# A change to a kernel

A Trainium2 kernel in raw Bass. Each change is traced through the code before it is run; then its result is given, and at the end why.

## The inputs

From the reference program:

~~~python
D_MODEL = 1024
BATCH = 1
SEQ = 512
DEPTH = 2
N_EVEN = (DEPTH + 1) // 2
N_ODD = DEPTH // 2
M_WIDTH = D_MODEL // 2
M_HEADS = 4
M_HEAD_DIM = M_WIDTH // M_HEADS
M_CONV = 4
QKV_BLOCK = 4
M_CHUNK = 64
S_WIDTH = D_MODEL // 2
S_GROUP = 16
S_GROUPS = S_WIDTH // S_GROUP
S_STATE = 64
DT_MIN = 1e-3
DT_MAX = 1e-1
IN_EVEN = 2 * M_WIDTH + S_WIDTH
MIX_EVEN = M_WIDTH + S_WIDTH
H_EXPAND = 128
H_HEADS = D_MODEL // H_EXPAND
H_WIDTH = H_HEADS * H_EXPAND
H_CHUNK = 64
IN_ODD = 4 * H_WIDTH
D_FF = -(-8 * D_MODEL // (3 * 256)) * 256
EPS = 1e-6
GRID_W = 64
CHUNK = 128
Q_BLOCK = 128
N_HEADS = 8
N_KV_HEADS = 2
HEAD_DIM = 64
GQA_GROUP = N_HEADS // N_KV_HEADS
ATTN_WIDTH = N_HEADS * HEAD_DIM
KV_WIDTH = N_KV_HEADS * HEAD_DIM
SG_HEADS = 8
SG_HEAD_DIM = 64
SG_WIDTH = SG_HEADS * SG_HEAD_DIM
MIX_WIDTH = ATTN_WIDTH + SG_WIDTH
IN_WIDTH = ATTN_WIDTH + 2 * KV_WIDTH + 2 * SG_WIDTH
D_FF_2 = 2816
CONV_W = 3
ROPE_THETA = 10000.0
_drawn_inputs = setup_inputs
def setup_inputs(seed=0):
    out = dict(first_inputs(seed))
    for name, value in second_inputs(seed + 1).items():
        if name != "x":
            out[name + "_2"] = value
    return out
def setup_inputs(seed=0):
    import zlib
    import numpy as np
    out = dict(_drawn_inputs(seed))
    spreads = {}
    factors = {'ab_conv_b': 3.871,
     'ab_a_re': 8.0,
     'ab_b_glu': 8.0,
     'c_lb_raw': 7.497,
     'q_norm_g_2': 7.096,
     'k_norm_g_2': 7.112,
     'sg_norm_g_2': 6.507,
     'sg_b_2': 3.343,
     'conv_b_2': 5.971}
    for name, (base, spread) in spreads.items():
        noise = np.random.default_rng([zlib.crc32(name.encode()), seed]).standard_normal(out[name].shape)
        drawn = base * np.exp(spread * noise) if base else spread * noise
        out[name] = __import__('jax').numpy.asarray(drawn.astype(out[name].dtype))
    for name, factor in factors.items():
        out[name] = (out[name] * factor).astype(out[name].dtype)
    return out
~~~

## The kernel

This version passes the check below. Parts that the changes do not touch are left out, as marked.

~~~python
from contextlib import ExitStack, contextmanager
import numpy as np
import concourse.bass as bass
from concourse import mybir
F32 = mybir.dt.float32
F32R = mybir.dt.float32r
ALU = mybir.AluOpType
ACT = mybir.ActivationFunctionType
AX = mybir.AxisListType
P = 128
SEQ = 512
D = 1024
KD = D // P
TT = SEQ // P
# ... lines 15 to 20 stand in the diff
SLAB_K = 8
DOWN = [8, 8, KF - 16]
M_HEADS = 4
GROUPS, GW, STATE = 32, 16, 64
STEP = 8
# ... lines 26 to 28 left out
HEAD = 64
# ... lines 30 to 38 left out
    at = 0
# ... lines 40 to 49 left out
def constants():
# ... lines 51 to 61 left out
    swap = (k[:, None] == (k[None, :] + HEAD) % P).astype(np.float32)
# ... lines 63 to 70 left out
    cos = np.cos(ang).astype(np.float32)
    sin = (np.sin(ang) * np.where(upper, 1, -1)[:, None]).astype(np.float32)
    partner = np.where(upper, k - 16, k + 16)
    turn = (k[:, None] == partner[None, :]).astype(np.float32)
# ... lines 75 to 77 left out
class Count:
    def __init__(self):
        self.seen, self.shift = {}, {}
    def __call__(self, sem, by=1):
        self.seen[sem.name] = self.seen.get(sem.name, 0) + by
# ... lines 83 to 85 left out
        return value if sem.name not in self.shift else self.shift[sem.name] + value
    @contextmanager
    def loop(self, eng, times, per):
        before = dict(self.seen)
# ... lines 90 to 92 left out
        self.shift = {}
        turn = {k: v - before.get(k, 0) for k, v in self.seen.items() if v != before.get(k, 0)}
# ... lines 95 to 98 left out
def program(nc, a, upto):
    ctx = ExitStack()
    with ctx:
# ... lines 102 to 109 left out
        def sem(name):
            return ctx.enter_context(nc.semaphore(name))
        w_raw = place("w_raw", [P, RING, SLAB_K, P])
        w_hi = place("w_hi", [P, RING, SLAB_K, P], F32R)
# ... lines 114 to 116 left out
        h_hi = place("h_hi", [P, KD, SEQ], F32R)
        h_lo = place("h_lo", [P, KD, SEQ], F32R)
# ... lines 119 to 124 left out
        shifted, ident, ones = lead[:, 0:2 * P], lead[:, P:2 * P], lead[:, 2 * P:3 * P]
# ... lines 126 to 131 left out
        swap = early[:, 1312:1440]
        sign = early[:, 1440:1441]
        eps = place("eps", [P, 1])
# ... lines 135 to 138 left out
        tmp = place("tmp", [P, 4, SEQ])
        small = place("small", [P, 256])
# ... lines 141 to 144 left out
        def m(name, shape, kb, dt=F32):
            assert M0 + 1024 * kb + 4 * int(np.prod(shape[1:])) <= M1, name
            return place(name, shape, dt, at=M0 + int(1024 * kb))
# ... lines 148 to 212 left out
        c_i = m("c_i", [P, SEQ], 84)
        c_o = m("c_o", [P, SEQ], 86)
        late = m("late", [P, 2 * SEQ + 2 * P], 0)
# ... lines 216 to 236 stand in the diff
        bank_free = [sem(f"bank{b}_free") for b in range(8)]
        raw_full = [sem(f"raw{s}_full") for s in range(RING)]
        hi_done = sem("hi_done")
        lo_done = sem("lo_done")
        slab_done = sem("slab_done")
        lead_in, x_in, early_in, rows_in = sem("lead_in"), sem("x_in"), sem("early_in"), sem("rows_in")
        s5_in_sem, lstm_in = sem("s5_in"), sem("lstm_in")
        x_turned, x_ready = sem("x_turned"), sem("x_ready")
        par_turned, par_ready = sem("par_turned"), sem("par_ready")
        eps_ready = sem("eps_ready")
        sq_ready, sum_ready, stat_ready, std_ready = (sem(k) for k in ("sq_ready", "sum_ready", "stat_ready", "std_ready"))
        inv_ready, scale_ready, pool_step = sem("inv_ready"), sem("scale_ready"), sem("pool_step")
        h_ready, hid_ready, evac_ready = sem("h_ready"), sem("hid_ready"), sem("evac_ready")
        act_for_dve, dve_for_act = sem("ffn_scalar_to_vector"), sem("ffn_vector_to_scalar")
        vector_step = sem("vector_step")
        scalar_step = sem("scalar_step")
# ... lines 253 to 259 stand in the diff
        def cols(w):
            return w.rearrange("(k p) n -> p k n", p=P)
        SIZE = {"ab_in": 12, "ab_glu": 4, "ab_out": 8, "ffn1": 44, "ffn2": 24, "c_in": 32, "c_out": 8,
# ... lines 263 to 269 left out
        def col(name, i=0):
            c = ROWS[name] + i
            return par[:, c:c + 1]
# ... lines 273 to 276 left out
        def _(sp):
# ... lines 278 to 294 left out
            def plain(w, tiles):
                w = cols(w)
                def turn(i):
# ... lines 298 to 300 left out
            def pairs(w, v, at):
                w, v = cols(w), cols(v)
                def turn(i):
# ... lines 304 to 307 left out
            def deep(w):
                w = cols(w)
                def turn(i):
# ... lines 311 to 324 left out
                plain(a["c_w_out"][0], 8)
            def ffn(i):
                pairs(a["ffn_w1"][i], a["ffn_w3"][i], 0)
# ... lines 328 to 334 stand in the diff
                pairs(a["w_up_2"][i], a["w_up_2"][i], D_FF)
                deep(a["w_down_2"][i])
            for part in [ab, lambda: ffn(0), c, lambda: ffn(1), lambda: gated(0), lambda: conv_ffn(0),
# ... lines 338 to 345 left out
        def _(pool):
# ... lines 347 to 394 left out
            def add_squares(sq):
                n(sq_ready, 1)
                for k in range(1, KD - 1):
# ... lines 398 to 400 left out
                    nc.gpsimd.tensor_tensor(sq_sum[:], sq[:, 0] if k == 1 else sq_sum[:], sq[:, k], ALU.add)\
                        .then_inc(pool_step if k < KD - 2 else sum_ready, 1)
# ... lines 403 to 417 left out
            for part, norms in enumerate(((sq_mix,), (sq_in, sq_ffn), (sq_in, sq_mix), (sq_in, sq_ffn), (sq_in,))):
# ... lines 419 to 421 left out
            for i in range(2):
                if upto <= 4 + 2 * i:
                    break
                if i:
                    add_squares(sq_ffn)
                pool.wait_ge(x_ready, 8 * (5 + 2 * i))
                pool.dma_start(late[:], a["late"]).then_inc(late_in, 16)
                pool.dma_start(sgw[:], a["sg_w_2"][i].rearrange("h p q -> p h q")).then_inc(late_in, 16)
                for h in range(8):
                    pool.dma_start(sgb[HEAD * (h % 2):HEAD * (h % 2) + HEAD, h // 2],
                                   a["sg_b_2"][i, h].partition_broadcast(HEAD)).then_inc(late_in, 16)
                pool.dma_start(sgn[:], a["sg_norm_g_2"][i].rearrange("h d -> (h d)").partition_broadcast(P))\
                    .then_inc(late_in, 16)
                n(sq_ready, 8)
# ... lines 436 to 438 left out
        def _(pe):
            n = Count()
            at = {"slab": 0, "bank": 0}
            def take(b):
                pe.wait_ge(bank_free[b], n(bank_free[b]))
                return bank[b]
            def product(hi, lo, slabs, tiles, last=None):
                for _ in range(tiles):
                    out = take(at["bank"] % RING)
                    kt = 0
                    for many in slabs:
                        s = at["slab"] % RING
                        pe.wait_ge(lo_done, n(lo_done))
                        for k in range(many):
                            if last and kt == sum(slabs) - 1:
                                pe.wait_ge(*last)
                            for w, v in ((w_hi, hi), (w_lo, hi), (w_hi, lo)):
                                mm = nc.tensor.matmul(out[:], w[:, s, k], v[:, kt],
                                                      start=(kt == 0 and w is w_hi and v is hi),
                                                      stop=(kt == sum(slabs) - 1 and v is lo))
                            kt += 1
                        mm.then_inc(slab_done, 1)
                        at["slab"] += 1
                    at["bank"] += 1
            def products(hi, lo, slabs, tiles, last=None):
                times = tiles // RING
                per = [(lo_done, RING * len(slabs))] + [(bank_free[b], 1) for b in range(RING)]
                if times == 1:
                    product(hi, lo, slabs, RING, last)
                    return
                with n.loop(pe, times, per):
# ... lines 470 to 487 stand in the diff
            def from_h(tiles):
                group(h_hi, h_lo)
                product(h_hi, h_lo, [KD], -(GROUP - tiles) % RING)
                if tiles - GROUP >= RING:
                    products(h_hi, h_lo, [KD], (tiles - GROUP) // RING * RING)
            def sums(squares, tiles):
                out = take(4)
                if tiles == KD:
                    pe.wait_ge(sum_ready, n(sum_ready))
                    n(sq_ready, KD - 1)
                    terms = [sq_sum[:], squares[:, KD - 1]]
                else:
                    terms = [squares[:, k] for k in range(tiles)]
                pe.wait_ge(sq_ready, n(sq_ready, 1 if tiles == KD else tiles))
                for t in range(TT):
                    for k, term in enumerate(terms):
                        mm = nc.tensor.matmul(out[:, t:t + 1], term[:, t * P:(t + 1) * P], ones[:, 0:1], start=(k == 0),
                                              stop=(k == len(terms) - 1))
                mm.then_inc(stat_ready, 1)
                out = take(5)
                pe.wait_ge(inv_ready, n(inv_ready))
                for t in range(TT):
                    mm = nc.tensor.matmul(out[:, t * P:(t + 1) * P], inv[:, t:t + 1].to_broadcast([P, P]), ident,
                                          start=True, stop=True)
                mm.then_inc(scale_ready, 1)
# ... lines 513 to 620 left out
                    nc.tensor.matmul(out[:], ones, lstm_t[:, 2], start=True, stop=True).then_inc(lstm["pe_to_vector"], 1)
                    out = take(3)
                    pe.wait_ge(lstm["scalar_to_pe"], n(lstm["scalar_to_pe"]))
                    nc.tensor.matmul(out[:], ones, lstm_t[:, 0], start=True, stop=True).then_inc(lstm["pe_to_scalar"], 1)
# ... lines 625 to 643 left out
            def c():
# ... lines 645 to 647 left out
                with n.loop(pe, C_HEADS, per):
# ... lines 649 to 662 left out
                    mm.then_inc(hgrn["pe_to_vector"], 1)
# ... lines 664 to 669 left out
                    mm.then_inc(hgrn["pe_to_vector"], 1)
                    out = take(2)
                    pe.wait_ge(hgrn["vector_to_pe"], n(hgrn["vector_to_pe"], 2))
# ... lines 673 to 681 left out
                    nc.tensor.matmul(out[:], ones, c_o[:], start=True, stop=True).then_inc(hgrn["pe_to_scalar"], 1)
                pe.wait_ge(h_ready, n(h_ready, C_HEADS))
                products(h_hi, h_lo, [8], 8)
# ... lines 685 to 757 stand in the diff
                down()
            for part in [ab, lambda: ffn(0), c, lambda: ffn(1), lambda: gated(0), lambda: conv_ffn(0),
                         lambda: gated(1), lambda: conv_ffn(1)][:upto]:
                part()
            pe.wait_ge(x_ready, KD * (1 + upto))
            for t in range(TT):
                for v in range(2):
                    out = take(4 + (2 * t + v) % 4)
                    for k in range(4):
                        mm = nc.tensor.transpose(out[:, k * P:(k + 1) * P], x[:, 4 * v + k, t * P:(t + 1) * P], ident)
                    mm.then_inc(out_turned, 1)
        @block.scalar
        def _(act):
            n = Count()
            at = {"split": 0, "bank": 0}
            def split():
                if at["split"] < N_SLABS:
                    s = at["split"] % RING
                    act.wait_ge(raw_full[s], n(raw_full[s], 16))
                    nc.scalar.activation(w_hi[:, s], w_raw[:, s], ACT.Copy).then_inc(hi_done, 1)
# ... lines 778 to 796 left out
            def squares(src, dst, wait=None):
                for k in range(src.shape[1]):
                    if wait is not None:
                        act.wait_ge(wait, n(wait))
                    nc.scalar.activation(dst[:, k], src[:, k], ACT.Square).then_inc(sq_ready, 1)
# ... lines 802 to 894 left out
            def ab():
# ... lines 896 to 899 left out
                for t in range(12):
                    slab()
                    b = turned_bank()
                    if t < 4:
                        ins = nc.scalar.activation(xm[:, t], bank[b][:], ACT.Copy)
                    elif t < 8:
                        ins = nc.scalar.activation(zs[:, t - 4], bank[b][:], ACT.Silu)
                    else:
                        ins = nc.scalar.activation(us[:, t - 8], bank[b][:].rearrange("p (c i) -> p i c", i=STEP), ACT.Copy)
# ... lines 909 to 925 left out
            def c():
# ... lines 927 to 941 left out
                with n.loop(act, C_HEADS, [(hgrn["vector_to_scalar"], 2), (hgrn["pe_to_scalar"], 4)]) as h:
                    nc.scalar.activation(c_i[:].unsqueeze(1), ic[:, bass.ds(h, 1)], ACT.Copy).then_inc(hgrn["scalar_to_pe"], 1)
                    act.wait_ge(hgrn["vector_to_scalar"], n(hgrn["vector_to_scalar"]))
                    nc.scalar.activation(c_f[:], c_f[:], ACT.Ln).then_inc(hgrn["scalar_to_vector"], 1)
                    act.wait_ge(hgrn["vector_to_scalar"], n(hgrn["vector_to_scalar"]))
                    nc.scalar.activation(c_e[:], c_b[:], ACT.Exp)
                    nc.scalar.activation(tmp[:, 0], c_d[:], ACT.Exp)
                    nc.scalar.activation(tmp[:, 1], c_d[:], ACT.Exp, scale=-1.0).then_inc(hgrn["scalar_to_vector"], 1)
                    act.wait_ge(hgrn["pe_to_scalar"], n(hgrn["pe_to_scalar"]))
                    nc.scalar.activation(c_it[:].rearrange("p t w -> p (t w)"), bank[4][:], ACT.Copy).then_inc(bank_free[4], 1)
                    act.wait_ge(hgrn["pe_to_scalar"], n(hgrn["pe_to_scalar"]))
                    nc.scalar.activation(c_kt[:].rearrange("p t w -> p (t w)"), bank[5][:], ACT.Copy).then_inc(bank_free[5], 1)
                    act.drain().then_inc(hgrn["scalar_to_pe"], 1)
                    act.wait_ge(hgrn["pe_to_scalar"], n(hgrn["pe_to_scalar"]))
                    nc.scalar.activation(c_o[:], bank[2][:], ACT.Square).then_inc(hgrn["scalar_to_pe"], 1)
                    act.wait_ge(hgrn["pe_to_scalar"], n(hgrn["pe_to_scalar"]))
                    nc.scalar.activation(tmp[:, 2], bank[3][:], ACT.Sqrt, bias=eps[:, 0:1], scale=1.0 / P)\
                        .then_inc(hgrn["scalar_to_vector"], 1)
                leave(y_mix, sq_mix, 1)
            def gated(i):
# ... lines 962 to 1016 stand in the diff
                load_root()
                def body(i):
                    for t in range(RING):
# ... lines 1020 to 1022 left out
                        if sq is not None:
                            act.wait_ge(x_ready, n(x_ready))
                        split()
                        if sq is not None:
                            k = bass.ds(i * RING + t, 1)
                            nc.scalar.activation(sq[:, k], x[:, k], ACT.Square).then_inc(sq_ready, 1)
                turns(2, RING * slabs, body, [(x_ready, RING)] if sq is not None else [])
                at["bank"] += KD
            def conv_ffn(i):
# ... lines 1032 to 1034 left out
                def body(j):
                    for p in range(2):
                        for v in range(2):
                            slab()
                            k = j * 2 + (p + v * KF + base)
                            nc.scalar.activation(tmp[:, 2 * p + v], bank[(first + 2 * p + v) % RING][:], ACT.Identity,
                                                 scale=col_at("up_conv", k + 2 * KF), bias=col_at("up_conv", k + 6 * KF))\
# ... lines 1042 to 1056 left out
        def _(dve):
# ... lines 1058 to 1076 left out
            def step(ins):
                ins.then_inc(vector_step, 1)
                n(vector_step)
            def settle(s=vector_step):
                dve.wait_ge(s, n.now(s))
            def own(ins, s):
                ins.then_inc(s, 1)
                n(s)
            def flag(s):
                dve.drain().then_inc(s, 1)
            def tt(out, x0, x1, op):
                step(nc.vector.tensor_tensor(out, x0, x1, op))
# ... lines 1089 to 1107 left out
            def normal_h(src, gain, k0=0):
                inverse()
                for k in range(0, src.shape[1], 2):
                    ts_ = [tmp[:, (k + j) % 4] for j in range(2)]
                    for j in range(2):
                        stt(ts_[j], src[:, k + j], col(gain[0], gain[1] + k + j), bank[5][:], ALU.mult, ALU.mult)
                    settle()
                    parts_of_h(ts_, k0 + k)
                flag(bank_free[5])
# ... lines 1117 to 1127 left out
            def only_split(slabs):
                for _ in range(slabs):
                    split()
                    n(slab_done)
# ... lines 1132 to 1136 left out
            def s5_prepare():
# ... lines 1138 to 1167 left out
                nc.vector.tensor_scalar(v[5], v[5], PI_IN, -PI_IN, ALU.min, ALU.max).then_inc(prep["vector_to_scalar"], 1)
# ... lines 1169 to 1209 left out
                for m_ in (1, 2, 4):
# ... lines 1211 to 1214 left out
                    a_, b_ = slice(1, m_ + 1), slice(m_ + 1, 2 * m_ + 1)
# ... lines 1216 to 1233 left out
                nc.vector.tensor_tensor(s5_q[:], s5_q[:], s5_big[:], ALU.add).then_inc(prep["vector_to_pe"], 1)
# ... lines 1235 to 1240 left out
                nc.vector.tensor_tensor(s5_out[:], s5_out[:], s5_big[:], ALU.subtract).then_inc(prep["vector_to_scalar"], 1)
# ... lines 1242 to 1433 left out
            def c():
# ... lines 1435 to 1466 left out
                with n.loop(dve, C_HEADS, per) as h:
# ... lines 1468 to 1509 left out
                    ts(h_hi[:, k], tmp[:, 0:1], 1.0, None, ALU.mult, None)
                    settle()
                    own(nc.vector.tensor_tensor(h_lo[:, k], tmp[:, 0:1], h_hi[:, k].bitcast(F32), ALU.subtract), h_ready)
                    settle(h_ready)
                leave(1)
# ... lines 1515 to 1589 stand in the diff
                def body(i):
                    for t in range(RING):
                        only_split(slabs - 1)
# ... lines 1593 to 1595 left out
                        own(nc.vector.tensor_tensor(x[:, k], x[:, k], bank[b][:].unsqueeze(1), ALU.add), x_ready)
# ... lines 1597 to 1599 left out
                at["bank"] += KD
            def conv_ffn(i):
# ... lines 1602 to 1604 left out
                def body(j):
                    for p in range(2):
                        only_split(2)
                        for v in range(2):
# ... lines 1609 to 1614 left out
                            ins = nc.vector.scalar_tensor_tensor(c_[:, 0:SEQ - 1], bank[b][:, 1:SEQ],
# ... lines 1616 to 1682 left out
~~~

## The check

Each version is built for the chip and then run in the instruction-level simulator with its race detector on. The run must end, and the outputs must be finite and agree with the reference within bounds. A version can fail by a data race, a semaphore race, a deadlock, NaN or inf, wrong values, a read of memory that it has not written, or a refusal by the build. The simulator fills memory that was never written with NaN and refuses most reads of bytes that still belong to an earlier tile.

## Change 1, to the kernel above

~~~diff
--- before.py
+++ after.py
@@ -15,6 +15,9 @@
 D_FF = 2816
 KF = D_FF // P
 EPS = 1e-6
+UNITS = 8 * TT
+MIX_AT = (8, 12, 16, 20)
+IN_ORDER = [4, 5, 0, 1, 2, 3, 10, 11, 12, 13, 6, 7, 8, 9]
 RING = 4
 AHEAD = 4
 GROUP = 3
@@ -216,21 +219,29 @@
         cos, sin = late[:, 0:SEQ], late[:, SEQ:2 * SEQ]
         turn, halves = late[:, 2 * SEQ:2 * SEQ + P], late[:, 2 * SEQ + P:2 * SEQ + 2 * P]
         qa = m("qa", [P, 5, SEQ], 6)
-        k_swap = m("k_swap", [P, SEQ], 84)
         va = m("va", [P, SEQ], 16)
         ua = m("ua", [P, 4, SEQ], 18)
         vva = m("vva", [P, 4, SEQ], 26)
         v_tok = m("v_tok", [P, TT, P], 34)
         vv_tok = m("vv_tok", [P, TT, SEQ], 36)
         sgw = m("sgw", [P, 8, P], 44)
+        mixed = m("mixed", [P, SEQ], 44)
         sgw_t = m("sgw_t", [P, 8, P], 48)
         sgb = m("sgb", [P, 4, P], 52)
         sgn = m("sgn", [P, SEQ], 54)
-        prob = m("prob", [P, 2, SEQ], 56)
-        prob_t = m("prob_t", [P, TT, SEQ], 60)
-        oa = m("oa", [P, 4, SEQ], 68)
-        g_t = m("g_t", [P, 4, SEQ], 76)
-        g_small = small[:, 64:128]
+        k_pad = m("k_pad", [P, 4, SEQ], 56)
+        prob = tmp
+        prob_t = [m("prob_t0", [P, TT, SEQ], 64), m("prob_t1", [P, TT, SEQ], 26)]
+        qk_sq = m("qk_sq", [P, 5, SEQ], 72)
+        oa = m("oa", [P, 4, SEQ], 72)
+        oa_sq = m("oa_sq", [P, 4, SEQ], 80)
+        ua_sq = m("ua_sq", [P, 4, SEQ], 36)
+        head_dev = small[:, 64:64 + 40]
+        gate_dev = small[:, 104:104 + 32]
+        top_score = small[:, 136:140]
+        shift = small[:, 140:144]
+        total = small[:, 144:148]
+        share = small[:, 148:152]
         bank = [ctx.enter_context(nc.psum_tensor(f"bank{b}", [P, 512], F32)) for b in range(8)]
         us_dram = nc.dram_tensor("us_dram", [4 * P, STEP, CH], F32, kind="Internal").ap()
         ys_dram = nc.dram_tensor("ys_dram", [4 * P, STEP, CH], F32, kind="Internal").ap()
@@ -253,7 +264,15 @@
         def five(name):
             return {k: sem(f"{name}_{k}") for k in ("pe_to_vector", "pe_to_scalar", "vector_to_pe",
                                                      "scalar_to_pe", "vector_to_scalar", "scalar_to_vector")}
-        prep, s5, lstm, hgrn, att = five("prep"), five("s5"), five("lstm"), five("hgrn"), five("att")
+        prep, s5, lstm, hgrn = five("prep"), five("s5"), five("lstm"), five("hgrn")
+        qk_squared, qk_summed, qk_rooted, qk_inverted, qk_spread, qk_normal, qk_partner, k_turned, q_turned = (
+            sem(f"qk_{k}") for k in ("squared", "summed", "rooted", "inverted", "spread", "normal", "partner", "k", "q"))
+        k_swapped, v_in, v_turned, v_copied = (sem(k) for k in ("k_swapped", "v_in", "v_turned", "v_copied"))
+        vv_in, sgw_turned, sgw_copied, vv_turned, vv_copied, vv_summed, vv_rooted, vv_normal, gate_mixed, gated_ready = (
+            sem(k) for k in ("vv_in", "sgw_turned", "sgw_copied", "vv_turned", "vv_copied", "vv_summed", "vv_rooted",
+                             "vv_normal", "gate_mixed", "gated_ready"))
+        score_ready, max_ready, exp_ready, prob_ready, prob_turned, prob_copied, head_done = (
+            sem(k) for k in ("score_ready", "max_ready", "exp_ready", "prob_ready", "prob_turned", "prob_copied", "head_done"))
         us_stored, us_loaded, ys_stored, ys_loaded = (sem(k) for k in ("us_stored", "us_loaded", "ys_stored", "ys_loaded"))
         late_in, us_ready, ys_ready = sem("late_in"), sem("us_ready"), sem("ys_ready")
         out_turned, out_ready, out_stored = sem("out_turned"), sem("out_ready"), sem("out_stored")
@@ -328,7 +347,7 @@
                 deep(a["ffn_w2"][i])
             def gated(i):
                 w = cols(a["w_in_2"][i])
-                for t in range(14):
+                for t in IN_ORDER:
                     load(w[:, :, t * P:(t + 1) * P])
                 plain(a["w_o_2"][i], 8)
             def conv_ffn(i):
@@ -470,18 +489,18 @@
                     product(hi, lo, slabs, RING, last)
                 at["slab"] += (times - 1) * RING * len(slabs)
                 at["bank"] += (times - 1) * RING
-            def group(hi, lo):
+            def group(hi, lo, order=range(KD)):
                 outs = [take((at["bank"] + t) % RING) for t in range(GROUP)]
-                for k in range(KD):
+                for j, k in enumerate(order):
                     pe.wait_ge(h_ready, n(h_ready))
                     for t in range(GROUP):
                         s = (at["slab"] + t) % RING
-                        if k == 0:
+                        if j == 0:
                             pe.wait_ge(lo_done, n(lo_done))
                         for w, v in ((w_hi, hi), (w_lo, hi), (w_hi, lo)):
-                            mm = nc.tensor.matmul(outs[t][:], w[:, s, k], v[:, k], start=(k == 0 and w is w_hi and v is hi),
-                                                  stop=(k == KD - 1 and v is lo))
-                        if k == KD - 1:
+                            mm = nc.tensor.matmul(outs[t][:], w[:, s, k], v[:, k], start=(j == 0 and w is w_hi and v is hi),
+                                                  stop=(j == KD - 1 and v is lo))
+                        if j == KD - 1:
                             mm.then_inc(slab_done, 1)
                 at["slab"] += GROUP
                 at["bank"] += GROUP
@@ -685,73 +704,100 @@
                 sums(sq_mix, KD)
             def gated(i):
                 sums(sq_ffn if i else sq_in, KD)
-                from_h(14)
+                group(h_hi, h_lo)
+                product(h_hi, h_lo, [KD], 4)
+                out = take(4)
+                pe.wait_ge(qk_squared, n(qk_squared, 5))
                 pe.wait_ge(late_in, n(late_in, 16 * 11))
+                for t in range(TT):
+                    for j in range(5):
+                        c = 2 * (5 * t + j)
+                        mm = nc.tensor.matmul(out[:, c:c + 2], qk_sq[:, j, t * P:(t + 1) * P], halves[:, 0:P:HEAD],
+                                              start=True, stop=True)
+                mm.then_inc(qk_summed, 1)
+                product(h_hi, h_lo, [KD], 1)
+                pe.wait_ge(qk_inverted, n(qk_inverted))
+                for j in (4, 0, 1, 2, 3):
+                    out = take(4 + j % 4)
+                    for t in range(TT):
+                        for hh in range(2):
+                            c = 2 * (5 * t + j) + hh
+                            mm = nc.tensor.matmul(out[HEAD * hh:HEAD * hh + HEAD, t * P:(t + 1) * P],
+                                                  head_dev[:, c:c + 1].to_broadcast([P, HEAD]), ident, start=True, stop=True)
+                    mm.then_inc(qk_spread, 1)
+                product(h_hi, h_lo, [KD], 1)
+                for j in (4, 0, 1, 2, 3):
+                    out = take(4 + j % 4)
+                    pe.wait_ge(qk_normal, n(qk_normal))
+                    nc.tensor.matmul(out[:], turn, qa[:, j], start=True, stop=True).then_inc(qk_partner, 1)
+                product(h_hi, h_lo, [KD], 1)
+                out = take(4)
+                pe.wait_ge(k_turned, n(k_turned))
+                nc.tensor.matmul(out[:], swap, qa[:, 4], start=True, stop=True).then_inc(k_swapped, 1)
+                out = take(5)
+                pe.wait_ge(v_in, n(v_in))
+                for t in range(TT):
+                    mm = nc.tensor.transpose(out[:, t * P:(t + 1) * P], va[:, t * P:(t + 1) * P], ident)
+                mm.then_inc(v_turned, 1)
                 for v in range(2):
-                    out = take(4 + v)
+                    out = take(6 + v)
                     for h in range(4):
                         mm = nc.tensor.transpose(out[:, h * P:(h + 1) * P], sgw[:, 4 * v + h], ident)
-                    mm.then_inc(att["pe_to_scalar"], 1)
-                pe.wait_ge(att["scalar_to_pe"], n(att["scalar_to_pe"]))
-                out = take(6)
+                    mm.then_inc(sgw_turned, 1)
+                product(h_hi, h_lo, [KD], 1)
+                pe.wait_ge(vv_in, n(vv_in))
                 for t in range(TT):
-                    mm = nc.tensor.transpose(out[:, t * P:(t + 1) * P], va[:, t * P:(t + 1) * P], ident)
-                mm.then_inc(att["pe_to_scalar"], 1)
-                for t in range(TT):
-                    out = take((7, 4, 5, 6)[t])
+                    out = take(4 + t)
                     for f in range(4):
                         mm = nc.tensor.transpose(out[:, f * P:(f + 1) * P], vva[:, f, t * P:(t + 1) * P], ident)
-                    mm.then_inc(att["pe_to_scalar"], 1)
-                for t in range(5):
-                    out = take(4 + 2 * (t % 2))
-                    pe.wait_ge(att["scalar_to_pe"], n(att["scalar_to_pe"]))
-                    nc.tensor.matmul(out[:], halves, g_t[:, t % 2], start=True, stop=True).then_inc(att["pe_to_scalar"], 1)
-                    out = take(5 + 2 * (t % 2))
-                    pe.wait_ge(att["vector_to_pe"], n(att["vector_to_pe"]))
-                    nc.tensor.matmul(out[:], turn, qa[:, t], start=True, stop=True).then_inc(att["pe_to_vector"], 1)
-                pe.wait_ge(att["vector_to_pe"], n(att["vector_to_pe"]))
-                out = take(6)
-                nc.tensor.matmul(out[:], swap, qa[:, 4], start=True, stop=True).then_inc(att["pe_to_vector"], 1)
-                for j in range(4):
-                    out = take(j)
+                    mm.then_inc(vv_turned, 1)
+                product(h_hi, h_lo, [KD], 3)
+                def scores(u):
+                    h, t = u // TT, u % TT
+                    out = take(2 + u % 3)
+                    nc.tensor.matmul(out[:], qa[:, h // 2, t * P:(t + 1) * P], k_pad[:, 2 * (h // 4) + h % 2],
+                                     start=True, stop=True).then_inc(score_ready, 1)
+                def mix(j):
+                    out = take(5)
                     if j == 0:
-                        pe.wait_ge(att["vector_to_pe"], n(att["vector_to_pe"]))
+                        pe.wait_ge(vv_normal, n(vv_normal))
+                        pe.wait_ge(sgw_copied, n(sgw_copied))
                     for t in range(TT):
                         for hh in range(2):
                             mm = nc.tensor.matmul(out[HEAD * hh:HEAD * hh + HEAD, t * P:(t + 1) * P],
                                                   vv_tok[:, t, (2 * j + hh) * HEAD:(2 * j + hh + 1) * HEAD],
                                                   sgw_t[:, 2 * j + hh], start=True, stop=True)
-                    mm.then_inc(att["pe_to_vector"], 1)
-                def scores(u):
-                    h, t = u // TT, u % TT
-                    r = HEAD * (h % 2)
-                    keys = qa[r:r + HEAD, 4] if h // 4 == h % 2 else k_swap[r:r + HEAD]
-                    out = take(4 + u % 2)
-                    nc.tensor.matmul(out[:], qa[r:r + HEAD, h // 2, t * P:(t + 1) * P], keys, start=True, stop=True)\
-                        .then_inc(att["pe_to_vector"], 1)
+                    mm.then_inc(gate_mixed, 1)
+                def values(h):
+                    r, b = HEAD * (h % 2), (h // 2) % 2
+                    out = take(b) if h % 2 == 0 else bank[b]
+                    pe.wait_ge(prob_copied, n(prob_copied, TT))
+                    for s in range(TT):
+                        mm = nc.tensor.matmul(out[r:r + HEAD, :], v_tok[:, s, HEAD * (h // 4):HEAD * (h // 4) + HEAD],
+                                              prob_t[h % 2][:, s], start=(s == 0), stop=(s == TT - 1))
+                    mm.then_inc(head_done, 1)
+                pe.wait_ge(q_turned, n(q_turned))
+                pe.wait_ge(v_copied, n(v_copied))
                 scores(0)
-                for u in range(8 * TT):
-                    h, t = u // TT, u % TT
-                    if u + 1 < 8 * TT:
-                        scores(u + 1)
+                scores(1)
+                for u in range(UNITS):
+                    if u + 2 < UNITS:
+                        scores(u + 2)
                     out = take(6 + u % 2)
-                    pe.wait_ge(att["vector_to_pe"], n(att["vector_to_pe"]))
+                    pe.wait_ge(prob_ready, n(prob_ready))
                     for s in range(TT):
-                        mm = nc.tensor.transpose(out[:, s * P:(s + 1) * P], prob[:, u % 2, s * P:(s + 1) * P], ident)
-                    mm.then_inc(att["pe_to_scalar"], 1)
-                    if t == TT - 1:
-                        if h % 2 == 0:
-                            o = take(h // 2)
-                        r = HEAD * (h % 2)
-                        pe.wait_ge(att["scalar_to_pe"], n(att["scalar_to_pe"]))
-                        for s in range(TT):
-                            mm = nc.tensor.matmul(o[r:r + HEAD, :], v_tok[:, s, HEAD * (h // 4):HEAD * (h // 4) + HEAD],
-                                                  prob_t[:, s], start=(s == 0), stop=(s == TT - 1))
-                        mm.then_inc(att["pe_to_scalar"], 1)
-                for v in range(2):
-                    sums(g_t, 4)
-                pe.wait_ge(h_ready, n(h_ready, KD))
-                products(h_hi, h_lo, [8], 8)
+                        mm = nc.tensor.transpose(out[:, s * P:(s + 1) * P], prob[:, u % 4, s * P:(s + 1) * P], ident)
+                    mm.then_inc(prob_turned, 1)
+                    if u % TT == 1 and u > TT:
+                        values(u // TT - 1)
+                    if u in MIX_AT:
+                        mix(MIX_AT.index(u))
+                values(7)
+                sums(ua_sq, 4)
+                sums(oa_sq, 4)
+                group(h_hi, h_lo, (4, 5, 6, 7, 0, 1, 2, 3))
+                product(h_hi, h_lo, [KD], 1)
+                products(h_hi, h_lo, [KD], 4)
             def conv_ffn(i):
                 sums(sq_in, KD)
                 from_h(2 * KF)
@@ -962,55 +1008,65 @@
                 if i == 0:
                     squares(x, sq_in, x_ready)
                 deviation(D)
-                for t in range(14):
+                for t in IN_ORDER:
+                    if t == IN_ORDER[6]:
+                        act.wait_ge(qk_summed, n(qk_summed))
+                        nc.scalar.activation(head_dev, bank[4][:, 0:40], ACT.Sqrt, bias=eps[:, 0:1], scale=1.0 / HEAD)\
+                            .then_inc(qk_rooted, 1)
                     slab()
                     b = turned_bank()
-                    dst = qa[:, t] if t < 5 else va[:] if t == 5 else ua[:, t - 6] if t < 10 else vva[:, t - 10]
-                    nc.scalar.activation(dst, bank[b][:], ACT.Copy if t < 6 else ACT.Gelu_apprx_tanh).then_inc(bank_free[b], 1)
-                act.drain().then_inc(att["scalar_to_pe"], 1)
-                for v in range(2):
-                    act.wait_ge(att["pe_to_scalar"], n(att["pe_to_scalar"]))
-                    nc.scalar.activation(sgw_t[:, 4 * v:4 * v + 4].rearrange("p h w -> p (h w)"), bank[4 + v][:], ACT.Copy)\
-                        .then_inc(bank_free[4 + v], 1)
-                act.wait_ge(att["pe_to_scalar"], n(att["pe_to_scalar"]))
-                nc.scalar.activation(v_tok[:].rearrange("p t w -> p (t w)"), bank[6][:], ACT.Copy).then_inc(bank_free[6], 1)
-                for t in range(TT):
-                    b = (7, 4, 5, 6)[t]
-                    act.wait_ge(att["pe_to_scalar"], n(att["pe_to_scalar"]))
-                    nc.scalar.activation(vv_tok[:, t], bank[b][:], ACT.Copy).then_inc(bank_free[b], 1)
-                act.drain().then_inc(att["scalar_to_vector"], 1)
-                for t in range(5):
-                    nc.scalar.activation(g_t[:, t % 2], qa[:, t], ACT.Square).then_inc(att["scalar_to_pe"], 1)
-                    act.wait_ge(att["pe_to_scalar"], n(att["pe_to_scalar"]))
-                    nc.scalar.activation(g_t[:, 2 + t % 2], bank[4 + 2 * (t % 2)][:], ACT.Sqrt, bias=eps[:, 0:1], scale=1.0 / HEAD)\
-                        .then_inc(att["scalar_to_vector"], 1)
-                act.wait_ge(att["vector_to_scalar"], n(att["vector_to_scalar"]))
-                nc.scalar.activation(g_small[:, 0:32], g_small[:, 0:32], ACT.Sqrt, bias=eps[:, 0:1], scale=1.0 / HEAD)\
-                    .then_inc(att["scalar_to_vector"], 1)
+                    if t < 5:
+                        nc.scalar.activation(qk_sq[:, t], bank[b][:], ACT.Square).then_inc(qk_squared, 1)
+                        nc.scalar.activation(qa[:, t], bank[b][:], ACT.Copy).then_inc(bank_free[b], 1)
+                    elif t == 5:
+                        nc.scalar.activation(va[:], bank[b][:], ACT.Copy).then_inc(bank_free[b], 1)
+                        act.drain().then_inc(v_in, 1)
+                    else:
+                        dst = ua[:, t - 6] if t < 10 else vva[:, t - 10]
+                        nc.scalar.activation(dst, bank[b][:], ACT.Gelu_apprx_tanh).then_inc(bank_free[b], 1)
+                    if t == 13:
+                        act.drain().then_inc(vv_in, 1)
+                        act.wait_ge(v_turned, n(v_turned))
+                        nc.scalar.activation(v_tok[:].rearrange("p t w -> p (t w)"), bank[5][:], ACT.Copy).then_inc(bank_free[5], 1)
+                        act.drain().then_inc(v_copied, 1)
+                        for v in range(2):
+                            act.wait_ge(sgw_turned, n(sgw_turned))
+                            nc.scalar.activation(sgw_t[:, 4 * v:4 * v + 4].rearrange("p h w -> p (h w)"), bank[6 + v][:],
+                                                 ACT.Copy).then_inc(bank_free[6 + v], 1)
+                        act.drain().then_inc(sgw_copied, 1)
+                    if t == 6:
+                        for v in range(TT):
+                            act.wait_ge(vv_turned, n(vv_turned))
+                            nc.scalar.activation(vv_tok[:, v], bank[4 + v][:], ACT.Copy).then_inc(bank_free[4 + v], 1)
+                        act.drain().then_inc(vv_copied, 1)
+                act.wait_ge(vv_summed, n(vv_summed))
+                nc.scalar.activation(gate_dev, gate_dev, ACT.Sqrt, bias=eps[:, 0:1], scale=1.0 / HEAD).then_inc(vv_rooted, 1)
                 def exps(u):
-                    act.wait_ge(att["vector_to_scalar"], n(att["vector_to_scalar"]))
-                    nc.scalar.activation(prob[:, u % 2], bank[4 + u % 2][:], ACT.Exp, bias=g_small[:, 34 + u % 2:35 + u % 2],
-                                         scale=HEAD ** -0.5, accum_out=g_small[:, 36 + u % 2:37 + u % 2])\
-                        .then_inc(att["scalar_to_vector"], 1)
+                    act.wait_ge(max_ready, n(max_ready))
+                    nc.scalar.activation(prob[:, u % 4], bank[2 + u % 3][:], ACT.Exp, bias=shift[:, u % 4:u % 4 + 1],
+                                         scale=HEAD ** -0.5, accum_out=total[:, u % 4:u % 4 + 1]).then_inc(exp_ready, 1)
+                def head_out(j):
+                    act.wait_ge(head_done, n(head_done, 2))
+                    nc.scalar.activation(oa_sq[:, j], bank[j % 2][:], ACT.Square).then_inc(sq_ready, 1)
+                    nc.scalar.activation(oa[:, j], bank[j % 2][:], ACT.Copy).then_inc(bank_free[j % 2], 1)
                 exps(0)
-                for u in range(8 * TT):
+                for u in range(UNITS):
+                    if u + 1 < UNITS:
+                        exps(u + 1)
                     h, t = u // TT, u % TT
-                    if u + 1 < 8 * TT:
-                        exps(u + 1)
-                    act.wait_ge(att["pe_to_scalar"], n(att["pe_to_scalar"]))
-                    nc.scalar.activation(prob_t[:, :, t * P:(t + 1) * P], bank[6 + u % 2][:].rearrange("p (s w) -> p s w", s=TT),
+                    act.wait_ge(prob_turned, n(prob_turned))
+                    nc.scalar.activation(prob_t[h % 2][:, :, t * P:(t + 1) * P], bank[6 + u % 2][:].rearrange("p (s w) -> p s w", s=TT),
                                          ACT.Copy).then_inc(bank_free[6 + u % 2], 1)
-                    if t == TT - 1:
-                        act.drain().then_inc(att["scalar_to_pe"], 1)
-                        act.wait_ge(att["pe_to_scalar"], n(att["pe_to_scalar"]))
-                        if h % 2:
-                            nc.scalar.activation(oa[:, h // 2], bank[h // 2][:], ACT.Copy).then_inc(bank_free[h // 2], 1)
-                act.drain().then_inc(scalar_step, 1)
-                act.wait_ge(scalar_step, n(scalar_step))
-                squares(oa, g_t)
+                    act.drain().then_inc(prob_copied, 1)
+                    if t == 2 and h % 2 == 0 and h:
+                        head_out(h // 2 - 1)
+                    j = u - MIX_AT[-1] - 4
+                    if 0 <= j < 4:
+                        if j == 0:
+                            act.wait_ge(gated_ready, n(gated_ready, 4))
+                        nc.scalar.activation(ua_sq[:, j], ua[:, j], ACT.Square).then_inc(sq_ready, 1)
                 deviation(4 * P)
-                act.wait_ge(att["vector_to_scalar"], n(att["vector_to_scalar"]))
-                squares(ua, g_t)
+                head_out(3)
                 deviation(4 * P)
                 stay(1, sq_in)
             def stay(slabs, sq):
@@ -1515,75 +1571,94 @@
                 add_normal(y_mix, 40)
             def gated(i):
                 normal_h(x, ("attn_norm", 8 * i))
-                only_split(14)
-                at["bank"] += 14
+                for v, half in enumerate((slice(HEAD, P), slice(0, HEAD), slice(HEAD, P), slice(0, HEAD))):
+                    step(nc.vector.memset(k_pad[half, v], 0.0))
+                only_split(6)
+                dve.wait_ge(qk_rooted, n(qk_rooted))
+                own(nc.vector.reciprocal(head_dev, head_dev), qk_inverted)
+                flag(bank_free[4])
+                only_split(1)
                 dve.wait_ge(late_in, 16 * 11 * (i + 1))
-                dve.wait_ge(att["scalar_to_vector"], n(att["scalar_to_vector"]))
-                for t in range(5):
-                    dve.wait_ge(att["scalar_to_vector"], n(att["scalar_to_vector"]))
-                    flag(bank_free[4 + 2 * (t % 2)])
-                    step(nc.vector.reciprocal(tmp[:, 0], g_t[:, 2 + t % 2]))
-                    settle()
-                    nc.vector.scalar_tensor_tensor(qa[:, t], qa[:, t], col("q_norm" if t < 4 else "k_norm", i), tmp[:, 0],
-                                                   ALU.mult, ALU.mult).then_inc(att["vector_to_pe"], 1)
-                    dve.wait_ge(att["pe_to_vector"], n(att["pe_to_vector"]))
-                    tt(tmp[:, 1], bank[5 + 2 * (t % 2)][:], sin, ALU.mult)
-                    tt(qa[:, t], qa[:, t], cos, ALU.mult)
-                    settle()
-                    flag(bank_free[5 + 2 * (t % 2)])
-                    tt(qa[:, t], qa[:, t], tmp[:, 1], ALU.add)
-                settle()
-                flag(att["vector_to_pe"])
-                dve.wait_ge(att["pe_to_vector"], n(att["pe_to_vector"]))
-                step(nc.vector.tensor_copy(k_swap[:], bank[6][:]))
-                settle()
-                flag(bank_free[6])
+                for j in (4, 0, 1, 2, 3):
+                    dve.wait_ge(qk_spread, n(qk_spread))
+                    own(nc.vector.scalar_tensor_tensor(qa[:, j], qa[:, j], col("q_norm" if j < 4 else "k_norm", i),
+                                                       bank[4 + j % 4][:], ALU.mult, ALU.mult), qk_normal)
+                    flag(bank_free[4 + j % 4])
+                only_split(1)
+                settle(qk_normal)
+                for place_, j in enumerate((4, 0, 1, 2, 3)):
+                    a_, b = tmp[:, place_ % 4], 4 + j % 4
+                    dve.wait_ge(qk_partner, n(qk_partner))
+                    tt(a_, bank[b][:], sin, ALU.mult)
+                    tt(qa[:, j], qa[:, j], cos, ALU.mult)
+                    settle()
+                    flag(bank_free[b])
+                    if j == 4:
+                        own(nc.vector.tensor_tensor(qa[:, j], qa[:, j], a_, ALU.add), k_turned)
+                    else:
+                        tt(qa[:, j], qa[:, j], a_, ALU.add)
+                    if j == 0:
+                        settle(k_turned)
+                        step(nc.vector.tensor_copy(k_pad[0:HEAD, 0], qa[0:HEAD, 4]))
+                        step(nc.vector.tensor_copy(k_pad[HEAD:P, 3], qa[HEAD:P, 4]))
+                        only_split(1)
+                    if j == 2:
+                        only_split(1)
+                dve.wait_ge(k_swapped, n(k_swapped))
+                step(nc.vector.tensor_copy(k_pad[0:HEAD, 2], bank[4][0:HEAD]))
+                step(nc.vector.tensor_copy(k_pad[HEAD:P, 1], bank[4][HEAD:P]))
+                flag(bank_free[4])
+                flag(q_turned)
+                only_split(2)
+                dve.wait_ge(vv_copied, n(vv_copied))
                 for t in range(TT):
                     tt(tmp[:, t], vv_tok[:, t], vv_tok[:, t], ALU.mult)
                 settle()
                 for t in range(TT):
-                    step(nc.vector.tensor_reduce(g_small[:, 8 * t:8 * t + 8], tmp[:, t].rearrange("p (h d) -> p h d", h=8),
+                    step(nc.vector.tensor_reduce(gate_dev[:, 8 * t:8 * t + 8], tmp[:, t].rearrange("p (h d) -> p h d", h=8),
                                                  AX.X, ALU.add))
-                settle()
-                flag(att["vector_to_scalar"])
-                dve.wait_ge(att["scalar_to_vector"], n(att["scalar_to_vector"]))
-                step(nc.vector.reciprocal(g_small[:, 0:32], g_small[:, 0:32]))
+                flag(vv_summed)
+                only_split(2)
+                dve.wait_ge(vv_rooted, n(vv_rooted))
+                settle()
+                step(nc.vector.reciprocal(gate_dev, gate_dev))
                 settle()
                 for t in range(TT):
                     tt(vv_tok[:, t].rearrange("p (h d) -> p h d", h=8), vv_tok[:, t].rearrange("p (h d) -> p h d", h=8),
-                       g_small[:, 8 * t:8 * t + 8].unsqueeze(2).to_broadcast([P, 8, HEAD]), ALU.mult)
+                       gate_dev[:, 8 * t:8 * t + 8].unsqueeze(2).to_broadcast([P, 8, HEAD]), ALU.mult)
                 settle()
                 for t in range(TT):
                     tt(vv_tok[:, t], vv_tok[:, t], sgn[:], ALU.mult)
-                settle()
-                flag(att["vector_to_pe"])
-                for j in range(4):
-                    dve.wait_ge(att["pe_to_vector"], n(att["pe_to_vector"]))
-                    tt(tmp[:, j].rearrange("p (c w) -> p c w", c=TT), bank[j][:].rearrange("p (c w) -> p c w", c=TT),
-                       sgb[:, j].unsqueeze(1).to_broadcast([P, TT, P]), ALU.add)
-                    settle()
-                    flag(bank_free[j])
-                    tt(ua[:, j], ua[:, j], tmp[:, j], ALU.mult)
-                settle()
+                flag(vv_normal)
                 def maxima(u):
-                    dve.wait_ge(att["pe_to_vector"], n(att["pe_to_vector"]))
-                    step(nc.vector.tensor_reduce(g_small[:, 32 + u % 2:33 + u % 2], bank[4 + u % 2][:], AX.X, ALU.max))
-                    settle()
-                    nc.vector.tensor_scalar(g_small[:, 34 + u % 2:35 + u % 2], g_small[:, 32 + u % 2:33 + u % 2], -HEAD ** -0.5,
-                                            None, ALU.mult).then_inc(att["vector_to_scalar"], 1)
+                    c = u % 4
+                    dve.wait_ge(score_ready, n(score_ready))
+                    step(nc.vector.tensor_reduce(top_score[:, c:c + 1], bank[2 + u % 3][:], AX.X, ALU.max))
+                    settle()
+                    own(nc.vector.tensor_scalar(shift[:, c:c + 1], top_score[:, c:c + 1], -HEAD ** -0.5, None, ALU.mult), max_ready)
                 maxima(0)
-                for u in range(8 * TT):
-                    if u + 1 < 8 * TT:
-                        maxima(u + 1)
-                    dve.wait_ge(att["scalar_to_vector"], n(att["scalar_to_vector"]))
-                    flag(bank_free[4 + u % 2])
-                    step(nc.vector.reciprocal(g_small[:, 38 + u % 2:39 + u % 2], g_small[:, 36 + u % 2:37 + u % 2]))
-                    settle()
-                    nc.vector.tensor_scalar(prob[:, u % 2], prob[:, u % 2], g_small[:, 38 + u % 2:39 + u % 2], None, ALU.mult)\
-                        .then_inc(att["vector_to_pe"], 1)
+                maxima(1)
+                for u in range(UNITS):
+                    if u + 2 < UNITS:
+                        maxima(u + 2)
+                    c = u % 4
+                    dve.wait_ge(exp_ready, n(exp_ready))
+                    step(nc.vector.reciprocal(share[:, c:c + 1], total[:, c:c + 1]))
+                    flag(bank_free[2 + u % 3])
+                    settle()
+                    own(nc.vector.tensor_scalar(prob[:, c], prob[:, c], share[:, c:c + 1], None, ALU.mult), prob_ready)
+                    if u - 1 in MIX_AT:
+                        j = MIX_AT.index(u - 1)
+                        dve.wait_ge(gate_mixed, n(gate_mixed))
+                        tt(mixed[:].rearrange("p (c w) -> p c w", c=TT), bank[5][:].rearrange("p (c w) -> p c w", c=TT),
+                           sgb[:, j].unsqueeze(1).to_broadcast([P, TT, P]), ALU.add)
+                        settle()
+                        flag(bank_free[5])
+                        own(nc.vector.tensor_tensor(ua[:, j], ua[:, j], mixed[:], ALU.mult), gated_ready)
+                settle(prob_ready)
+                at["bank"] += len(IN_ORDER)
+                normal_h(ua, ("sg_gain", 4 * i), 4)
                 normal_h(oa, ("attn_gain", 4 * i), 0)
-                flag(att["vector_to_scalar"])
-                normal_h(ua, ("sg_gain", 4 * i), 4)
                 add_result(1)
             def add_result(slabs):
                 first = at["bank"]
~~~

### Trace

1. The hunks in order.
 - Constants: `UNITS` = 32, `MIX_AT`, `IN_ORDER`.
 - Buffers: `k_swap` and `g_t` go. `k_pad` 56-64, `prob_t` at 64-72 and 26-34, `qk_sq` 72-82, `oa` 72-80, `oa_sq` 80-88, `ua_sq` 36-44 and `mixed` 44-46 come in; `prob = tmp`; slices of `small` 64-152.
 - Semaphores: `att` becomes about 30 named ones.
 - Loader: tiles in `IN_ORDER`.
 - PE: `group` takes an order; `gated` is rewritten (banks 0-7).
 - ACT: `gated` is rewritten.
 - DVE: `gated` is rewritten, `normal_h(ua)` before `normal_h(oa)`.

2. Weight tiles. PE consumes 3+4+1+1+1+1+3 = 14. ACT walks 14 entries. DVE splits 6+1+1+1+1+2+2 = 14. The loader uses the same order: index 0 is t=4, 1 is t=5, 2-5 are t=0..3, 6-9 are t=10..13, 10-13 are t=6..9. The output projection takes 3+1+4 = 8, as before. Counts agree.

3. Does the interleaving deadlock? Slabs run four ahead; the bodies of `split`/`slab` are partly left out, so slab s+4 is taken to follow `slab_done` of s.
 - PE finishes indices 0-6, then needs five `qk_squared`, all made by ACT index 5. ACT waits for `qk_summed` before index 6, and PE has already issued tile 6. DVE's first six splits are slabs 4-9, needing only ACT 0-5.
 - DVE's slab 10 needs tile 6; slab 11 needs tile 7, issued before the spreads; slab 12 (inside j=0) needs tile 8, issued before the partners.
 - Slab 13 (inside j=2) needs tile 9. PE reaches it after partners 4,0,1,2,3, whose banks 4,4,5,6,7 need just one partner-phase free: bank 4 from j=4. That flag precedes.
 - ACT index 9 splits slab 13 before it waits for `v_turned`. The bank 5 free from partner 1 does not wait for slab 13, and the bank 7 free from partner 3 then comes.
 - Slabs 14,15 need tiles 10,11; tile 11 follows the vv transposes, which need `vv_in` and banks freed by DVE (4) and ACT (5,6,7). ACT's `vv_summed` is flagged before DVE's last two splits. No cycle.

4. Query/key norm. Column c = 2*(5t+j)+hh runs 0..39, matching `head_dev` width 40. `halves[:, 0:P:HEAD]` picks columns 0 and 64, one per head, and is read after `late_in` 16*11, which equals 1+1+8+1 DMAs. Is `qa` complete when DVE reads it, given that `qk_squared` rides the Square ahead of the Copy? DVE gets there through `qk_spread`, behind `qk_rooted`, an ACT instruction after every `qa` Copy; the Trainium skill calls ACT strict FIFO. Ordered.

5. `k_pad`. Zeroed halves are upper, lower, upper, lower for slots 0-3. Filled are 0 lower and 3 upper from `qa[...,4]`, 1 upper and 2 lower from the swapped bank 4. Head 0 uses slot 0 (kv 0 low), head 1 slot 1 (kv 0 high), head 4 slot 2 (kv 1 low), head 5 slot 3 (kv 1 high). The other head in the same `qa` tile meets zeros. `flag(q_turned)` drains after all writes; both operands start at partition 0. Correct, and every byte is written.

6. Rotary temporaries: places 0 and 4 both use `tmp[:, 0]`; the first reader is settled by `settle(k_turned)` at j=0, so the reuse is safe.

7. Aliases. `mixed` over `sgw`: its first write waits for `gate_mixed`, after the transposes. `prob_t[1]` over `vva`: ACT writes at u=4, after `vv_turned`. `ua_sq` over `vv_tok`: ACT writes at u=24 after four `gated_ready`, each behind `gate_mixed`. `oa` over `qk_sq`: written at u=10. `prob` over `tmp`: DVE's last `tmp` reads, the reduces, precede `settle()` in `maxima(0)` and so `max_ready`. Top offset 88 KiB equals the old end of `c_o` (86+2).

8. Score pipeline. Bank 2+u%3: u=0→2, 1→3, 2→4, 3→2. In trip u PE issues `scores(u+2)`, needing the flag from DVE trip u-1; that trip needs `scores(u+1)` and the exp of u-1, both earlier. At u=31 the bank is 3. Slots of four: `exps(u+1)` overwrites slot u-3, and ACT has waited for `prob_turned(u-3)`. `shift` of u+2 overwrites u-2, whose `exp_ready` DVE has met. `total` of u+1 overwrites u-3, read before `prob_ready(u-3)`. All covered.

9. Values. `values(0)` runs at u=5, `values(3)` at 17, `values(6)` at 29, `values(7)` after the loop. Does ACT overwrite `prob_t[h%2]` too soon? Head h+2 writes at u=4h+8 after `prob_turned`, on a transpose later in PE order than `values(h)` (u=4h+5); the Trainium skill says matmuls complete in program order. `head_out(0)` at u=10 follows values 0 and 1; (1) at 18 follows 13 and 17; (2) at 26 follows 21 and 25. Bank 0 is retaken at u=21 and bank 1 at u=29, after their frees. The odd head writes partitions 64-127, so its start flag clears only its own quadrants.

10. Gate. `mix` runs at u=8,12,16,20; DVE handles it at 9,13,17,21 and frees bank 5. ACT needs all four at u=24. No circular wait. `ua` was written by ACT before `vv_rooted`, which DVE met.

11. `sq_ready`. Issue order is oa0, oa1, ua0, ua1, oa2, ua2, ua3, oa3. `sums(ua_sq, 4)` waits for four more, met by oa0, oa1, ua0, ua1. Can PE read ua2 and ua3 early? PE first runs `values(7)`, which waits for the last `prob_copied`, incremented by `act.drain()` at u=31; the drain covers squares issued at u=26 and 27. All increments come from ACT alone, so no second producer muddles the count. `sums(oa_sq, 4)` waits for all eight, ending with `head_out(3)`, placed after the first `deviation`. The pool's `n(sq_ready, 8)` still matches.

12. Tail. DVE takes `ua` into h tiles 4-7 first; `group` follows order 4..7,0..3, with start at j=0 and stop at j=7. `tmp` reuse follows `std_ready`, behind the last transposes. `oa[:, 3]` is read after the second `std_ready`, a later ACT instruction than its Copy. Bank 5 is freed by the first `normal_h` before the second `sums`. Slabs 14-17 are split already; 18-21 come from the `add_result` turns.

13. `small[:, 64:152]` reaches beyond the old 128; other users of `small` are left out, so nothing is concluded there.

14. Weighing: no fault follows from the printed lines. The riskiest access is PE's read of `ua_sq[:, 2:4]` under a count partly met by `oa_sq`; the drain behind `prob_copied` closes it. The forecast is a pass, with some doubt left by unseen lines.

Verdict before the run: it passes the check (chance of passing: 84 in 100).

### Result

The version passed the check.

## Why change 1 passed

A near version failed with a data race:

~~~text
RaceCondition: Serialization hazard (Pool instruction with Q7 core 4 writing SBUF partitions 64-79 then Pool instruction with Q7 core 0 writing SBUF partitions 64-79): the earlier instruction is Pool instruction #120 and engine Pool is only synchronized with Pool instructions through #119 when the current instruction issues; two Q7 cores both reading, or both writing, the same 16 SBUF partitions at the same time can corrupt data and hang the Pool engine (seen on trn2 hardware). Make the Pool engine wait for the earlier instruction's completion before it issues the current one.
Earlier instruction:
[cut]
~~~

From that version to this one (the hunks that bear on the fault; 5 others are left out):

~~~diff
--- before.py
+++ after.py
@@ -268,5 +268,5 @@
         qk_squared, qk_summed, qk_rooted, qk_inverted, qk_spread, qk_normal, qk_partner, k_turned, q_turned = (
             sem(f"qk_{k}") for k in ("squared", "summed", "rooted", "inverted", "spread", "normal", "partner", "k", "q"))
-        k_zero, k_swapped, v_in, v_turned, v_copied = (sem(k) for k in ("k_zero", "k_swapped", "v_in", "v_turned", "v_copied"))
+        k_swapped, v_in, v_turned, v_copied = (sem(k) for k in ("k_swapped", "v_in", "v_turned", "v_copied"))
         vv_in, sgw_turned, sgw_copied, vv_turned, vv_copied, vv_summed, vv_rooted, vv_normal, gate_mixed, gated_ready = (
             sem(k) for k in ("vv_in", "sgw_turned", "sgw_copied", "vv_turned", "vv_copied", "vv_summed", "vv_rooted",
@@ -445,7 +445,4 @@
                     add_squares(sq_ffn)
                 pool.wait_ge(x_ready, 8 * (5 + 2 * i))
-                for v, half in enumerate((slice(HEAD, P), slice(0, HEAD), slice(HEAD, P), slice(0, HEAD))):
-                    ins = nc.gpsimd.memset(k_pad[half, v], 0.0)
-                ins.then_inc(k_zero, 1)
                 pool.dma_start(late[:], a["late"]).then_inc(late_in, 16)
                 pool.dma_start(sgw[:], a["sg_w_2"][i].rearrange("h p q -> p h q")).then_inc(late_in, 16)
@@ -781,5 +778,4 @@
                     mm.then_inc(head_done, 1)
                 pe.wait_ge(q_turned, n(q_turned))
-                pe.wait_ge(k_zero, n(k_zero))
                 pe.wait_ge(v_copied, n(v_copied))
                 scores(0)
@@ -1575,4 +1572,6 @@
             def gated(i):
                 normal_h(x, ("attn_norm", 8 * i))
+                for v, half in enumerate((slice(HEAD, P), slice(0, HEAD), slice(HEAD, P), slice(0, HEAD))):
+                    step(nc.vector.memset(k_pad[half, v], 0.0))
                 only_split(6)
                 dve.wait_ge(qk_rooted, n(qk_rooted))
~~~

The easiest place to break was clearing the unused halves of `k_pad`. This version does it on the Vector engine: `step(nc.vector.memset(k_pad[half, v], 0.0))`. Both halves of each slot are written before `flag(q_turned)` drains, and PE waits for that before `scores(0)`.

The near version cleared them with `nc.gpsimd.memset(k_pad[half, v], 0.0)`. Its first operand starts at partition 64, so core 0 writes 64-79. The message's earlier write, by core 4 on 64-79, fits an operand starting at 0. It is likely the last add into `sq_sum`, which increments `sum_ready`; the message does not print the pair's lines. `pool.wait_ge(x_ready, ...)` stands between them, but the squares are taken from that same `x`, so it does not show the add finished.

The deciding rule comes from the message: two Q7 cores must not both write the same 16 partitions unless Pool has waited for the earlier instruction. Different tensors do not help. The Trainium skill supports it in that Pool program order is no barrier between cores.

The second `nc.gpsimd.memset` starts at 0 and covers only 0-63, so it does not meet the first. Moving the clears off Pool removes the shifted-start compute instructions from the printed Pool code. The simulator pass does not settle the chip.

The trace in hindsight. The forecast was right. Steps 3, 5, 7, 8 and 11 carried it: the slab interleave, the `k_pad` slots, the aliases, the score banks and the `sq_ready` order recount correctly.



The trace never asked which engine clears `k_pad`, so it did not meet the risk that failed the near version. Its named riskiest access, `ua_sq[:, 2:4]`, is closed by the drain behind the last `prob_copied`. Step 3 rested on partly left-out `split` and `slab` bodies, and step 13 left other users of `small` open; the pass settles both for the simulator. The `at["bank"] += len(IN_ORDER)`, which replaces `at["bank"] += 14` and moves after the loop, went unexamined.

To carry over. When partial-partition clears are added to a kernel whose Pool engine already runs full-width operations, check which engine issues them: on Pool, a start at 64 gives partitions 64-79 to core 0 instead of core 4, and needs a wait or an explicit drain where nothing yet shows an earlier full-width write finished.
